# A change to a kernel

A Trainium2 kernel in raw Bass. Each change is traced through the code before it is run; then its result is given, and at the end why.

## The inputs

From the reference program:

~~~python
D_MODEL = 2048
BATCH = 1
SEQ = 512
DEPTH = 1
GRID_W = 64
HEAD_DIM = 128
MIX_WIDTH = D_MODEL
NA_WIDTH = MIX_WIDTH // 2
DA_WIDTH = MIX_WIDTH - NA_WIDTH
NA_HEADS = NA_WIDTH // HEAD_DIM
DA_HEADS = DA_WIDTH // HEAD_DIM
DA_QK_DIM = HEAD_DIM // 2
NA_WIN_ROWS_MAX = 8
NA_WIN_COLS = 16
T5_BUCKETS = 32
T5_MAX_DIST = 128
D_FF = -(-8 * D_MODEL // (3 * 256)) * 256
Q_BLOCK = 128
EPS = 1e-6
PROJ_WIDTH = 3 * NA_WIDTH + 2 * DA_HEADS * 2 * DA_QK_DIM + DA_WIDTH
kernel_name = "hybrid_na_diffattn_adaln_block"
_drawn_inputs = setup_inputs
def setup_inputs(seed: int = 0) -> dict:
    key = jax.random.key(seed)
    ks = jax.random.split(key, 20)
    f32 = jnp.float32
    D = D_MODEL
    nrm = lambda k, shape, s: jax.random.normal(k, shape, f32) * s
    return {
        "x": nrm(ks[0], (BATCH, SEQ, D), 1.0),
        "c": nrm(ks[1], (BATCH, D), 1.0),
        "w_ada": nrm(ks[2], (DEPTH, D, 6 * D), 0.5 * D ** -0.5),
        "b_ada": nrm(ks[3], (DEPTH, 6 * D), 0.01),
        "norm1_g": 1.0 + nrm(ks[4], (DEPTH, D), 0.02),
        "w_in": nrm(ks[5], (DEPTH, D, PROJ_WIDTH), D ** -0.5),
        "na_rpb": nrm(ks[6], (DEPTH, NA_HEADS, 2 * NA_WIN_ROWS_MAX - 1, 2 * NA_WIN_COLS - 1), 0.5),
        "na_out_g": 1.0 + nrm(ks[7], (DEPTH, NA_WIDTH), 0.02),
        "da_lambda": nrm(ks[8], (DEPTH, 4, DA_QK_DIM), 0.1),
        "da_subln_g": 1.0 + nrm(ks[9], (DEPTH, HEAD_DIM), 0.02),
        "t5_table": nrm(ks[10], (T5_BUCKETS, DA_HEADS), 0.5),
        "w_out": nrm(ks[11], (DEPTH, MIX_WIDTH, D), MIX_WIDTH ** -0.5),
        "norm2_g": 1.0 + nrm(ks[12], (DEPTH, D), 0.02),
        "w_gate": nrm(ks[13], (DEPTH, D, D_FF), D ** -0.5),
        "w_up": nrm(ks[14], (DEPTH, D, D_FF), D ** -0.5),
        "w_down": nrm(ks[15], (DEPTH, D_FF, D), D_FF ** -0.5),
        "final_g": 1.0 + nrm(ks[16], (D,), 0.02),
    }
def setup_inputs(seed=0):
    import zlib
    import numpy as np
    out = dict(_drawn_inputs(seed))
    spreads = {}
    factors = {'b_ada': 3.978,
     'norm1_g': 8.0,
     'na_out_g': 8.0,
     'da_lambda': 5.745,
     'da_subln_g': 8.0,
     't5_table': 2.825,
     'norm2_g': 8.0,
     'final_g': 2.906}
    for name, (base, spread) in spreads.items():
        noise = np.random.default_rng([zlib.crc32(name.encode()), seed]).standard_normal(out[name].shape)
        drawn = base * np.exp(spread * noise) if base else spread * noise
        out[name] = __import__('jax').numpy.asarray(drawn.astype(out[name].dtype))
    for name, factor in factors.items():
        out[name] = (out[name] * factor).astype(out[name].dtype)
    return out
~~~

## The kernel

This version passes the check below. Parts that the changes do not touch are left out, as marked.

~~~python
import math
from contextlib import ExitStack
import numpy as np
import concourse.bass as bass
from concourse import mybir
from concourse.alu_op_type import AluOpType as ALU
F32 = mybir.dt.float32
F32R = mybir.dt.float32r
ACT = mybir.ActivationFunctionType
AX = mybir.AxisListType
P = 128
D = 2048
S = 512
KT = D // P
QB = S // P
NH = 16
NAH = 8
# ... lines 18 to 32 left out
HALF = KT // 2
# ... lines 34 to 42 left out
EPS = 1e-6
LAM_INIT = 0.8 - 0.6 * math.exp(-0.3 * 0)
BIG = 1e30
LAG = 1
# ... lines 47 to 59 stand in the diff
STR0 = MLP0 + 4 * NPL
DOWN0 = STR0 + NF * FS
SHIFT = 4 * HALF
SD0 = DOWN0 + SHIFT
# ... lines 64 to 69 left out
GRP0 = NH + KT // 2
# ... lines 71 to 79 left out
def layer(nc, x, c, w_ada, b_ada, norm1_g, w_first, w_in, rpb, na_g, lam_p, sub_g, t5, w_out, norm2_g, w_gu, w_down,
          final_g, out):
    ctx = ExitStack()
    with ctx:
# ... lines 84 to 87 left out
        def bank(name):
            return ctx.enter_context(nc.psum_tensor(name, [P, S], F32))
        h_at = (nc.sbuf_base + 31) // 32 * 32
        H = sb("H", 2 * KT * S, F32R)
        H_hi, H_lo = H[:, 0:KT * S], H[:, KT * S:2 * KT * S]
# ... lines 93 to 97 left out
        raw = sb("raw", RAW_A * PW)
# ... lines 99 to 163 left out
        keys_d = nc.dram_tensor("keys_d", [NK, P, S], F32, kind="Internal")
        PS = ctx.enter_context(nc.psum_tensor("PS", [P, 2 * S], F32))
        Pb = [bank("P0"), PS[:, 0:S]]
        Sb = [PS[:, S:2 * S], bank("S1")]
# ... lines 168 to 174 stand in the diff
        used = sem("used")
        ada_in = [sem("ada_in0"), sem("ada_in1")]
        first_in = [sem(f"first_in{i}") for i in range(8)]
        first_dot, ada_dot, kept = sem("first_dot"), sem("ada_dot"), sem("kept")
# ... lines 179 to 228 left out
        def form_parts(slot):
# ... lines 230 to 233 left out
            return [h[:, c0:c0 + 4 * S].rearrange("p (k c) -> p k c", c=S)[:, :, HS:S] for h in (H_hi, H_lo)]
# ... lines 235 to 246 left out
        LAND = {"T2": T2, "T3": T3, "H": (H_hi, H_lo, H_f), "T1": T1}
# ... lines 248 to 265 left out
        def b1_part(j):
            return [a[:, j * S:(j + 4) * S].rearrange("p (k c) -> p k c", c=S)[:, :, 0:HS] for a in (H_hi, H_lo, H_f)]
        def b2_part(j):
            return [a[:, (HALF + j) * S:(HALF + j + 2) * S] for a in (H_hi, H_lo, H_f)]
# ... lines 270 to 278 left out
            if not shift:
                return landings(slot, f + GRP0)
            return 16 * f + (landings(slot, FT - 1 + GRP0) + 16 * ((1, 2)[slot % 2] * HALF + 1 - FT))
        T_DONE = 6 * HALF
        def stage(u):
# ... lines 284 to 290 stand in the diff
        LATE_SLOTS = (2, 3, 0, 1)
        def piece_no(p, w, each):
            return 4 * p + (HEAD0 + w) if each == 4 else 6 * p + w
        def pieces_of(p):
            return 4 if p < NK else 6
# ... lines 296 to 323 left out
        def ada_of(p, form):
            each, u0 = ADA[form]
# ... lines 326 to 328 left out
        def score_bank(kind, q, m):
            return Sb[q % 2] if kind == "na" else (Sb, Tb)[q % 2][m]
# ... lines 331 to 334 left out
        def _(sp):
            def load(slot, src, cols):
                sp.dma_start(raw[:, slot * PW:slot * PW + cols], src).then_inc(raw_in[slot], 16)
            def load_head(p, w, each):
                piece = w + 2 * (each == 4 and w >= 2)
                if isinstance(p, int) and p < FIRST:
                    half, c0 = piece % 2, (3 * p + piece // 2) * P
# ... lines 342 to 345 left out
                load(w, w_in[bass.ds(6 * p + (piece - 6 * FIRST), 1)].rearrange("a p n -> (a p) n"), PW)
# ... lines 347 to 351 left out
            def load_mod(i):
                if i >= 4:
                    sp.wait_ge(mod_dot, i - 3)
                row = 2 * KT * (1 - i // KT) + 2 * (i % KT)
                sp.dma_start(mod_rows[i % 4].rearrange("p (j c) -> p j c", j=2),
                             w_ada[row:row + 2].rearrange("j p c -> p j c")).then_inc(mod_in[i % 4], 16)
            def load_keys(k):
                if k >= 4:
                    sp.wait_ge(lo_done, k - 3)
# ... lines 361 to 364 left out
                rows = w_in[0:6 * (KA - FIRST)].rearrange("(h w) p c -> p h w c", w=6)
                sp.dma_start(blocks(raw[:, r0 + 2 * P:r0 + KA * P]), rows[:, :, 2 + k // HALF, c0:c0 + P])\
                    .then_inc(keys_in[k % 4], 16)
            def load_late(i):
                slot = LATE_SLOTS[i % 4]
                if i in (2, 3):
                    sp.wait_ge(lo_done, KT - 4 + i - 1)
                elif i >= 4:
                    sp.wait_ge(lo_done, KT + i - 3)
                load(slot, w_in[6 * (KA - FIRST + i // 2) + 2 + i % 2], PW)
# ... lines 375 to 377 left out
            for k in range(KT):
                load_mod(k)
                load_keys(k)
                if k == KT - 3:
# ... lines 382 to 391 stand in the diff
            sp.wait_ge(key_stored[0], 16)
            load_key(0)
            def load_na_bias(a):
                for r in range(GR):
                    src = bass.AP(rpb_d, PAD + r * RC - SUB, [[RR * RC, NAH], [1, TC], [RC, GR], [1, 4 * SUB]])
                    sp.dma_start(na_rows[r:P:GR], src[bass.ds(a, 1)].rearrange("a p r e -> (a p) r e"))\
# ... lines 398 to 400 left out
            def next_head(p, each, v, loads):
                if v < loads:
                    if loads > each and v >= each:
                        sp.wait_ge(k_out, p + 1)
                    else:
                        sp.wait_ge(lo_done, piece_no(p, v, each) + 1)
# ... lines 407 to 409 left out
            for s in range(4):
                sp.wait_ge(key_stored[s], 16 * len(range(s, NK, 4)))
# ... lines 412 to 428 left out
            head_loads(1, "na4", 4, 4, True)
            with sp.Fori(2, NAH) as p:
                head_loads(p, "na4", 4, 4, True)
            head_loads(NAH, "na4", 4, 4)
            with sp.Fori(NAH + 1, NK - 1) as p:
                head_loads(p, "da4", 4, 4)
            head_loads(NK - 1, "da4", 4, 6)
            with sp.Fori(NK, NH - 1) as p:
                head_loads(p, "da6", 6, 6)
            for w in range(RAW_B):
                sp.wait_ge(lo_done, 6 * (NH - 1) + w + 1)
                load(w, w_out[PAIR_SRC[w]], PW)
            for j in range(4):
                sp.wait_ge(lo_done, WO0 + j + 1)
# ... lines 443 to 446 left out
            sp.wait_ge(weighed, 4 * NH)
# ... lines 448 to 450 left out
            with sp.Fori(1, KT // 2 - 1) as i:
                for v in range(AO):
                    if v < 4:
                        sp.wait_ge(lo_done, 4 * i + (WO0 + v + 1))
# ... lines 455 to 457 left out
            for j in range(4):
                sp.wait_ge(lo_done, MLP0 - 4 + j + 1)
                load(j, w_gu[PAIR_SRC[j]], PW)
            with sp.Fori(1, NPL) as f:
                for j in range(4):
                    sp.wait_ge(lo_done, 4 * f + (MLP0 + j - 3))
# ... lines 464 to 466 left out
            for slot, j in ((0, 0), (2, 2), (3, 3), (1, 1)):
                sp.wait_ge(lo_done, STR0 - 4 + j + 1)
                load_form(NPL, slot)
            with sp.Fori(NPL + 1, FT) as f:
                sp.wait_ge(lo_done, split_no(f, "S3") - NF)
                load_form(f, 0)
                sp.wait_ge(lo_done, split_no(f, "S1") - NF)
# ... lines 474 to 476 left out
                sp.wait_ge(lo_done, split_no(f, "S4") - NF)
# ... lines 478 to 491 left out
            sp.wait_ge(lo_done, split_no(FT - 1, "S3"))
            load_plain(0, 0, 0, 0)
            sp.wait_ge(lo_done, split_no(FT - 1, "S1"))
# ... lines 495 to 497 left out
            sp.wait_ge(lo_done, split_no(FT - 1, "S4"))
            load_plain(0, 0, 1, 1)
            for q in range(4):
                sp.wait_ge(lo_done, down_no(0, 0, q) + 1)
                load_plain(0, 1, *ORDER[q])
            with sp.Fori(2, HALF) as i:
                for q in range(4):
                    sp.wait_ge(lo_done, down_no(0, i, q - 3))
                    load_plain(0, i, *BY_HALF[q])
            for q, slot in enumerate((3, 1, 0, 2)):
                sp.wait_ge(lo_done, SD0 - 3 + q)
# ... lines 509 to 511 left out
            with sp.Fori(1, HALF) as i:
                sp.wait_ge(lo_done, form_done(i, "S3"))
                load_block(i, 0)
                sp.wait_ge(lo_done, form_done(i, "S1"))
# ... lines 516 to 518 left out
                sp.wait_ge(lo_done, form_done(i, "S4"))
                load_block(i, 1)
            sp.wait_ge(lo_done, split_no(FT + HALF - 1, "S3", SHIFT))
            load_plain(1, 0, 0, 0)
            sp.wait_ge(lo_done, split_no(FT + HALF - 1, "S1", SHIFT))
# ... lines 524 to 526 left out
            sp.wait_ge(lo_done, split_no(FT + HALF - 1, "S4", SHIFT))
            load_plain(1, 0, 1, 1)
            with sp.Fori(1, HALF - 1) as i:
                for q in range(4):
                    sp.wait_ge(lo_done, down_no(1, i, q - 3))
                    load_plain(1, i, *ORDER[q])
            for q in (0, 2, 1, 3):
                sp.wait_ge(lo_done, down_no(1, HALF - 2, 2 if q == 1 else q) + 1)
# ... lines 535 to 540 left out
        def _(pe):
            def tile(bank, w, j, src_hi, src_lo, k, start, stop):
# ... lines 543 to 547 left out
            def piece(n, slot, bank, src_hi, src_lo, kts, last_k, between=()):
                pe.wait_ge(lo_done, n + 1)
                for j, k in enumerate(kts):
                    if j in between:
                        between[j]()
                    mm = tile(bank, w_parts(slot), j, src_hi, src_lo, k, k == 0, k == last_k)
                mm.then_inc(used, 1)
            def pair(n, banks, ready, between1=(), between2=()):
                for order, slots, n1, between in ((PAIR1, (0, 2), n, between1), (PAIR2, (1, 2), n + 2, between2)):
                    seen = set()
                    for i, (b, k) in enumerate(order):
                        if i in between:
                            between[i]()
                        if b not in seen:
                            pe.wait_ge(lo_done, n1 + b + 1)
# ... lines 563 to 568 left out
            def half_kts(h):
                return range(HALF * h, HALF * h + HALF)
# ... lines 571 to 601 left out
            def turn_v(a, kind):
# ... lines 603 to 605 left out
                for k in range(QB):
                    tr = pe.transpose(Mb[:, k * P:k * P + P], vT[:, k * P:k * P + P], ident[:, :])
                tr.then_inc(v_turned, 1)
            def turn_na(a, g):
# ... lines 610 to 617 left out
                for j, part in enumerate(parts):
                    tr = pe.transpose(Tb[g][:, j * P:j * P + P], part, ident[:, :])
                tr.then_inc(turned, 2)
            def weigh_na(a, g):
# ... lines 622 to 635 left out
                if g == 0:
                    part(3, Ob[:, 0:2 * P], P, first=True).then_inc(weighed, 2)
                    return
                part(2, Ob[:, P:3 * P], 3 * P)
                part(1, Ob[:, 2 * P:4 * P], 5 * P)
                part(0, blocks(Ob[:, :])[:, 0:4:3, :], 0, last=True).then_inc(weighed, 2)
            def turn_probs(a, k):
# ... lines 643 to 646 left out
                for q in range(QB):
                    tr = pe.transpose(Tb[k % 2][:, q * P:q * P + P], E0[q][:, k * P:k * P + P], ident[:, :])
                tr.then_inc(turned, 1)
            def weigh(a, k):
# ... lines 651 to 657 left out
                pe.matmul(Ob[:, :], V_hi[:, cols], hi, start=(k == 0), stop=False)
                pe.matmul(Ob[:, :], V_hi[:, cols], lo, start=False, stop=False)
                pe.matmul(Ob[:, :], V_lo[:, cols], hi, start=False, stop=(k == QB - 1)).then_inc(weighed, 1)
            def head_sum(a):
                pe.wait_ge(o_sq, a - (NAH - 1))
                pe.matmul(Mb[:, :], ones[:, :], sq[:, 0:S], start=True, stop=True).then_inc(o_sum, 1)
            def all_sum(n_added):
                pe.wait_ge(sq_added, n_added)
                pe.matmul(Mb[:, :], ones[:, :], sqacc[:, :], start=True, stop=True).then_inc(stat_made, 1)
            def head_piece(p, w, each, between=()):
                piece(piece_no(p, w, each), w % 2, Pb[(w // 2) % 2], H_hi, H_lo, half_kts(w % 2), KT - 1, between)
            def token_sum(n):
                pe.wait_ge(last_added, n)
                pe.matmul(Mb[:, :], ones[:, :], sqacc[:, :], start=True, stop=True).then_inc(stat_made, 1)
# ... lines 672 to 693 left out
            def da_step6(p, a, prev=False, na_sum=False):
                scores(a, "da", 0)
                scores(a, "da", 1)
                pe.wait_ge(v_out, p)
                head_piece(p, 0, 6, {2: lambda: head_sum(a - 1) if prev else None})
                scores(a, "da", 2)
                scores(a, "da", 3)
                head_piece(p, 1, 6)
                turn_v(a, "da")
                pe.wait_ge(k_out, p)
                head_piece(p, 2, 6)
                if na_sum:
                    pe.wait_ge(o_out, a)
                    pe.wait_ge(v_ready, a + 1)
                    all_sum(NAH)
                turn_probs(a, 0)
                head_piece(p, 3, 6, at_mid(turn_probs, a, 1))
                weigh(a, 0)
                turn_probs(a, 2)
                pe.wait_ge(q_out, p + 1)
                head_piece(p, 4, 6, {HALF // 2: lambda: (weigh(a, 1), turn_probs(a, 3))})
                weigh(a, 2)
                weigh(a, 3)
                if na_sum:
                    pe.wait_ge(log_made, 2)
                    head_piece(p, 5, 6, {2: lambda: (scores(p, "da", 0), scores(p, "da", 1)), 4: lambda: head_sum(a)})
                else:
                    head_piece(p, 5, 6, {2: lambda: head_sum(a)})
# ... lines 722 to 726 left out
            for k in SUM_PE:
                pe.wait_ge(sq_made, k + 1)
                pe.matmul(Mb[:, :], ones[:, :], sq1[k % 4], start=(k == SUM_PE[0]), stop=False).then_inc(sq_summed, 1)
            pe.wait_ge(sq_folded, len(SUM_DVE) - 1)
            pe.matmul(Mb[:, :], ones[:, :], rstd[:, :], start=False, stop=True).then_inc(sq_summed, 1)
# ... lines 732 to 734 left out
            for k in range(KT):
                pe.wait_ge(lo_done, k + 1)
                pe.wait_ge(h_ready, k + 1)
                for b in range(KA):
                    mm = tile(key_banks[b], w_parts(k % 2), b, H_hi, H_lo, k, k == 0, k == KT - 1)
                mm.then_inc(used, 1)
# ... lines 741 to 747 stand in the diff
            pe.wait_ge(key_out, NK)
            head_piece(0, 2, 4)
            head_piece(0, 3, 4)
            na_step4(1, 0)
            with pe.Fori(2, NAH + 1) as p:
                na_step4(p, p - 1)
            da_step4(NAH + 1, NAH, False)
# ... lines 755 to 762 stand in the diff
                pe.wait_ge(mix_ready_p, k + 1) if k < MIX_POOL else pe.wait_ge(mix_ready, k - MIX_POOL + 1)
            pe.wait_ge(v_out, NH)
            pe.wait_ge(k_out, NH)
            pair(WO0, (Pb[1], Pb[0]), mix_tile,
# ... lines 767 to 771 left out
            pe.wait_ge(turned_out, 4 * NH)
            with pe.Fori(1, KT // 2) as i:
                for b in range(2):
                    m = 2 * i + b
                    pe.wait_ge(x_new, m - 1)
                    for h in range(2):
                        piece(2 * m + (WO0 + h), h, Tb[b], H_hi, H_lo, half_kts(h), KT - 1)
            token_sum(1)
            pe.wait_ge(lo_done, MLP0 + 1)
            for i in range(10):
                pe.matmul(Pb[1][:, :], W_hi[:, 0:P], W_hi[:, 0:S], start=True, stop=True)
            pair(MLP0, Pb, lambda k: pe.wait_ge(mlp_ready, k + 1))
            with pe.Fori(1, NPL) as f:
                for g in range(2):
                    pe.wait_ge(f_made if g else gated, f)
                    for h in range(2):
                        piece(4 * f + (MLP0 + 2 * g + h), h, Pb[g], H_hi, H_lo, half_kts(h), KT - 1)
            def column(src, k0, c0, step):
                return [[a[:, (k0 + j) * step + c0:(k0 + j) * step + c0 + HS] for a in src[0:2]] for j in range(HALF)]
            Hs = (H_hi, H_lo)
            B11, B21, B22 = column(Hs, 0, 0, S), column(Hs, HALF, 0, S), column(Hs, HALF, HS, S)
            T1c, T2c, T3c, T4c = [column(t, 0, 0, HS) for t in (T1, T2, T3, T4)]
            def form(f, a, bank, rhs, start=True, reopen=False, low_first=False, shift=0):
                wh, wl = form_parts(FORM_SLOT[a])
                out = bank[:, 0:S].rearrange("p (w c) -> p w c", w=2)
                for part in ("lo", "hi") if low_first else ("hi", "lo"):
                    pe.wait_ge(hi_done if part == "hi" else lo_done, split_no(f, a, shift))
# ... lines 799 to 805 left out
            def product_set(f, first=False):
                pe.wait_ge(gated, NPL) if first else pe.wait_ge(c11_made, nth(f) - 1)
                form(f, "A11", Pb[0], B11, reopen=True)
# ... lines 809 to 813 left out
                form(f, "A22", Pb[1], T4c)
                if not first:
                    pe.wait_ge(u_made, 4 * f - (4 * NPL + 3))
                form(f, "S2", Tb[0], T2c)
                if not first:
                    pe.wait_ge(u_made, 4 * f - 4 * NPL)
                form(f, "S3", Sb[1], T3c)
                if not first:
                    pe.wait_ge(c12_made, 2 * f - 2 * NPL)
                form(f, "S1", Sb[0], T1c, reopen=True)
                pe.wait_ge(p1_kept, nth(f))
                form(f, "A12", Pb[0], B21, start=False, reopen=True, low_first=True)
                pe.wait_ge(c2_made, 2 * f - (2 * NPL - 2))
                form(f, "S4", Sb[0], B22, start=False, reopen=True)
            product_set(NPL, True)
            with pe.Fori(NPL + 1, FT) as f:
                product_set(f)
            def down_pair(c, i, banks, banks_free, where, order=ORDER, f_wait=None):
                for q, (h, b) in enumerate(order):
# ... lines 833 to 837 left out
                    pe.wait_ge(lo_done, down_no(c, i, q) + 1)
# ... lines 839 to 848 left out
            OM = (Ob, Mb)
# ... lines 850 to 852 left out
            down_pair(0, 1, Tb, lambda b: pe.wait_ge(u_made, 4 * FS - 3), EARLY, BY_HALF)
            pe.wait_ge(f_ready, 2 * PH + len(MOVED))
            with pe.Fori(1, HALF // 2) as j:
                down_pair(0, 2 * j, OM, added(2 * j, KT), LATE, BY_HALF)
                down_pair(0, 2 * j + 1, Tb, added(2 * j + 1, KT), LATE, BY_HALF)
            def down_set(f, first=False):
# ... lines 859 to 861 left out
                form(f, "A11", Pb[0], B11, reopen=True, shift=SHIFT)
# ... lines 863 to 865 left out
                form(f, "A22", Pb[1], T4c, shift=SHIFT)
# ... lines 867 to 869 left out
                form(f, "S2", Tb[0], T2c, shift=SHIFT)
                pe.wait_ge(u_made, 4 * f - 4 * NPL)
                form(f, "S3", Sb[1], T3c, shift=SHIFT)
                pe.wait_ge(c12_made, 2 * f - 2 * NPL)
                form(f, "S1", Sb[0], T1c, reopen=True, shift=SHIFT)
# ... lines 875 to 877 left out
                form(f, "A12", Pb[0], B21, start=False, reopen=True, low_first=True, shift=SHIFT)
                pe.wait_ge(c2_made, 2 * f - (2 * NPL - 2))
                form(f, "S4", Sb[0], B22, start=False, reopen=True, shift=SHIFT)
            down_set(FT, True)
            with pe.Fori(FT + 1, FT + HALF) as f:
                down_set(f)
            down_pair(1, 0, OM, lambda b: pe.wait_ge(x_new, 2 * KT + 2 * HALF - 2), EARLY, f_wait="last")
            down_pair(1, 1, Tb, lambda b: pe.wait_ge(x_new, 3 * KT), EARLY)
            with pe.Fori(1, HALF // 2 - 1) as j:
                down_pair(1, 2 * j, OM, added(2 * j, 3 * KT), EARLY)
                down_pair(1, 2 * j + 1, Tb, added(2 * j + 1, 3 * KT), EARLY)
            down_pair(1, HALF - 2, OM, added(HALF - 2, 3 * KT), EARLY)
            down_pair(1, HALF - 1, Tb, added(HALF - 1, 3 * KT), EARLY, BY_TILE)
            token_sum(2)
        @block.scalar
        def _(act):
# ... lines 894 to 914 left out
            def take_v4(p, kind):
                if kind == "na":
                    last = NSUB - 1
                    dst, src = key_subs(vT, False), key_subs(Pb[1][:, :], True)
# ... lines 919 to 921 left out
                else:
                    take_out(p, 3, 4, (vT, Pb[1][:, :]), v_out, 1.0)
            def take_turned_na(a, g):
# ... lines 925 to 927 left out
                act.activation(PN_hi[:, g * S:g * S + S], Tb[g][:, :], ACT.Copy).then_inc(t_high, 2)
            def take_turned(a, k):
# ... lines 930 to 932 left out
                act.activation(PT[k % 2][0], Tb[k % 2][:, :], ACT.Copy).then_inc(t_high, 1)
            def take_v_high(a):
                act.wait_ge(v_turned, a + 1)
                act.activation(V_hi, Mb[:, :], ACT.Copy).then_inc(v_high, 1)
            def o_square(a):
                act.wait_ge(weighed, 4 * a + 4)
                act.activation(sq[:, 0:S], Ob[:, :], ACT.Square).then_inc(o_sq, 1)
            def inverse_root(width, log_sem, n, done):
                act.activation(root[:, :], Mb[:, :], ACT.Ln, bias=eps[:, 0:1], scale=1.0 / width).then_inc(log_sem, 1)
# ... lines 942 to 995 left out
            def da_step6(p, a, prev=False, na_sum=False):
                split_head(p, 1, 6)
                if prev:
                    o_square(a - 1)
                exp(a, "da", 0)
                if prev:
                    o_rooted(a - 1)
                exp(a, "da", 1)
                split_head(p, 2, 6)
                exp(a, "da", 2)
                exp(a, "da", 3)
                split_head(p, 3, 6)
                take_q(p, 6, "da")
                take_v_high(a)
                split_head(p, 4, 6)
                take_turned(a, 0)
                if na_sum:
                    all_root(2, NAH * P)
                take_turned(a, 1)
                split_head(p, 5, 6)
                take_out(p, 3, 6, (k_hi, Pb[1][:, :]), k_high, 1.0)
                take_turned(a, 2)
                take_turned(a, 3)
                split(WO0, 0, 0, landings(0, p + 1)) if na_sum else split_head(p + 1, 0, 6)
                if na_sum:
                    o_square(a)
                    act.wait_ge(lo_done, WO0)
                    act.wait_ge(na_scaled, NAH)
                    act.wait_ge(used, WO0 - 1)
                    for k in range(4):
                        mix_high(k)
                    o_rooted(a)
                    split(WO0 + 1, 2, 1, landings(1, NH), slot_free=0)
                    for k in range(4, HALF):
                        mix_high(k)
                else:
                    o_square(a)
                    o_rooted(a)
                take_out(p, 5, 6, (vT, Pb[0][:, :]), v_out, 1.0)
            def mix_high(k):
                act.activation(H_hi[:, k * S:k * S + S], X[:, k * S:k * S + S], ACT.Copy).then_inc(mix_hi, 1)
# ... lines 1037 to 1054 left out
            for k in range(KT):
# ... lines 1056 to 1060 left out
                act.wait_ge(xn_made, k + 1)
                act.activation(H_hi[:, k * S:k * S + S], X[:, k * S:k * S + S], ACT.Copy).then_inc(h_hi, 1)
            def split_late(i):
                split(KT + i, i % 2, LATE_SLOTS[i % 4], 16 * (i // 4 + 1))
            def take_early_key(e):
# ... lines 1066 to 1072 stand in the diff
                    .then_inc(shift_hi, 1)
            split_late(0)
            take_early_key(0)
            split_late(1)
# ... lines 1077 to 1085 left out
            for j in range(KB - 1):
# ... lines 1087 to 1089 left out
                take_early_key(KA + j)
# ... lines 1091 to 1097 left out
            take_early_key(NK - 1)
# ... lines 1099 to 1107 left out
            with act.Fori(2, NAH) as p:
                na_step4(p, "na", p - 1)
            na_step4(NAH, "da", NAH - 1)
            da_step4(NAH + 1, NAH, False)
            with act.Fori(NAH + 2, NK - 1) as p:
# ... lines 1113 to 1120 stand in the diff
                if j == 4:
                    i, j = i + 1, 0
                split(4 * i + (WO0 + j), j % 2 if slot is None else slot, j, landings(j, i + NH),
                      slot_free=slot_free)
# ... lines 1125 to 1135 left out
            act.wait_ge(o_out, NH - 1)
# ... lines 1137 to 1145 left out
            act.wait_ge(o_out, NH)
            mix_high(KT - 1)
            with act.Fori(1, KT // 2) as i:
# ... lines 1149 to 1152 left out
            for k in range(KT):
                act.wait_ge(t_made, k + 1)
                act.activation(H_hi[:, k * S:k * S + S], E0[k % 4], ACT.Identity, bias=mod[:, 3 * KT + k:3 * KT + k + 1])\
# ... lines 1156 to 1160 left out
            def t_high_half(u):
                for i, t in enumerate((T1, T3, T2, T4)):
# ... lines 1163 to 1173 left out
            act.activation(gate, Pb[0][:, :], ACT.Silu).then_inc(gated, 1)
            for f in range(1, NPL):
# ... lines 1176 to 1181 left out
                act.activation(gate, Pb[0][:, :], ACT.Silu).then_inc(gated, 1)
# ... lines 1183 to 1187 left out
            def keep_p1(f, first):
# ... lines 1189 to 1191 left out
                act.activation(p1s, Pb[0][:, 0:S], ACT.Copy).then_inc(p1_kept, 1)
            def keep_11(f):
                act.wait_ge(used, form_no(f, 6))
                act.wait_ge(f_made, f)
                act.activation(gate_a, Pb[0][:, HS:S], ACT.Copy).then_inc(b_kept, 1)
# ... lines 1197 to 1217 left out
            with act.Fori(NPL + 1, FT - 1) as f:
# ... lines 1219 to 1234 left out
            def t_high_down(u):
                for i, t in enumerate((T1, T3, T2, T4)):
# ... lines 1237 to 1272 left out
            def keep_p1_down(f):
                act.wait_ge(used, form_no(f, 1, SHIFT))
                act.wait_ge(c12_made, 2 * f - 2 * NPL)
                act.activation(p1s, Pb[0][:, 0:S], ACT.Copy).then_inc(p1_kept, 1)
# ... lines 1277 to 1317 left out
        def _(dve):
            def split(n, slot, raw_slot, cols=PW):
                dve.wait_ge(hi_done, n + 1)
                hi, lo = w_parts(slot)
                dve.tensor_tensor(lo[:, 0:cols], raw[:, raw_slot * PW:raw_slot * PW + cols], hi[:, 0:cols].bitcast(F32),
                                  ALU.subtract).then_inc(lo_done, 1)
# ... lines 1324 to 1329 left out
            def ada(p, form, v):
                u, _ = ada_of(p, form)
                if v == 0:
                    dve.wait_ge(kept, p)
                dve.wait_ge(ada_in[v % 2], 8 * u + 16 * (v // 2 + 1))
                dot(adar[:, (v % 2) * 1024:(v % 2) * 1024 + 1024], v, ada_dot)
# ... lines 1336 to 1382 left out
            def take_v(a):
                dve.wait_ge(v_high, a + 1)
                dve.tensor_tensor(V_lo, Mb[:, :], V_hi.bitcast(F32), ALU.subtract).then_inc(v_ready, 1)
            def turned_low(a, k):
                dve.wait_ge(t_high, 4 * a + (k + 1))
                hi, lo = PT[k % 2]
                dve.tensor_tensor(lo, Tb[k % 2][:, :], hi.bitcast(F32), ALU.subtract).then_inc(turned_out, 1)
            def turned_low_na(a, g):
                dve.wait_ge(t_high, 4 * a + 2 * g + 2)
                at = slice(g * S, g * S + S)
                dve.tensor_tensor(PN_lo[:, at], Tb[g][:, :], PN_hi[:, at].bitcast(F32), ALU.subtract).then_inc(turned_out, 2)
            def q_low(a, bank, kind):
                dve.wait_ge(q_high, a + 1)
                if kind == "na":
                    lo, q, hi = q_tiles(q_lo[:, :], False), q_tiles(bank[:, :], True), q_tiles(q_hi.bitcast(F32), False)
                else:
                    lo, q, hi = blocks(q_lo[:, :]), backwards(bank[:, :]), blocks(q_hi.bitcast(F32))
# ... lines 1400 to 1403 left out
            def take_o(a, kind):
                if kind == "na":
                    dve.wait_ge(weighed, 4 * a + 4)
                    dst = X[:, bass.ds(a * S, S)].rearrange("p (r c) -> p r c", r=GR)
                    dve.tensor_copy(dst, Ob[:, :].rearrange("p (c r) -> p r c", r=GR)[:, ::-1, ::-1]).then_inc(o_out, 1)
# ... lines 1409 to 1411 left out
                dve.scalar_tensor_tensor(dst, backwards(Ob[:, :]), gsub[:, 0:1], backwards(rstd[:, :]), ALU.mult, ALU.mult)\
# ... lines 1413 to 1426 left out
            def na_step4(p, a, pkind):
# ... lines 1428 to 1430 left out
                ada(p, "na4", 0)
# ... lines 1432 to 1437 left out
                ada(p, "na4", 1)
                q_low(p, Pb[0], pkind)
# ... lines 1440 to 1442 left out
                ada(p, "na4", 2)
                turned_low_na(a, 1)
                ada(p, "na4", 3)
                split_head(p + 1, 0, 4)
                take_o(a, "na")
                ada(p, "na4", 4)
                ada(p, "na4", 5)
                keep(p, "na4")
            def da_step4(p, a, prev, following=4):
# ... lines 1452 to 1460 left out
                normalise(a, "da", 2)
                bias_scores(a, "da", 3)
                take_v(a)
                split_head(p, 3, 4)
# ... lines 1465 to 1477 stand in the diff
                split_head(p, 1, 6)
                bias_scores(a, "da", 1)
                normalise(a, "da", 0)
                bias_scores(a, "da", 2)
                split_head(p, 2, 6)
                normalise(a, "da", 1)
                if prev:
                    take_o(a - 1, "da")
                bias_scores(a, "da", 3)
                split_head(p, 3, 6)
                normalise(a, "da", 2)
                normalise(a, "da", 3)
                take_v(a)
                ada(p, "da6", 0)
                ada(p, "da6", 1)
                split_head(p, 4, 6)
                turned_low(a, 0)
                turned_low(a, 1)
                ada(p, "da6", 2)
                q_low(p, Pb[0], "da")
                split_head(p, 5, 6)
                ada(p, "da6", 3)
# ... lines 1500 to 1510 stand in the diff
                p, a = NH - 1, NH - 2
                bias_scores(a, "da", 0)
                split_head(p, 1, 6)
                bias_scores(a, "da", 1)
# ... lines 1515 to 1525 left out
                q_low(p, Pb[0], "da")
# ... lines 1527 to 1531 left out
                k_low(p, Pb[1][:, :])
# ... lines 1533 to 1556 left out
            for i, k in enumerate(SUM_DVE[2:]):
# ... lines 1558 to 1564 left out
            def mod_row(i):
                dve.wait_ge(mod_in[i % 4], 16 * (i // 4 + 1))
                col = KT + i if i < KT else i - KT
                dve.tensor_tensor_reduce(mod_rows[i % 4], mod_rows[i % 4], csb[:, :], 1.0, 0.0, ALU.mult, ALU.add,
                                         modp[:, col:col + 1]).then_inc(mod_dot, 1)
# ... lines 1570 to 1577 left out
            def h_low(k):
                dve.wait_ge(h_hi, k + 1)
                dve.tensor_tensor(H_lo[:, k * S:k * S + S], X[:, k * S:k * S + S],
                                  H_hi[:, k * S:k * S + S].bitcast(F32), ALU.subtract).then_inc(h_ready, 1)
            def split_keys(k):
# ... lines 1583 to 1585 left out
                dve.tensor_tensor(lo, raw[:, r0:r0 + PW], hi.bitcast(F32), ALU.subtract).then_inc(lo_done, 1)
            mod_row(0)
# ... lines 1588 to 1590 left out
            for k in range(KT):
                split_keys(k)
                h_low(k)
                if k + 1 < KT:
                    mod_row(k + 1)
                    scale_column(k + 1)
                    scale_x(k + 1)
            def split_late(i):
                split(KT + i, i % 2, LATE_SLOTS[i % 4])
            def shift_low(k):
                dve.wait_ge(shift_hi, k + 1)
                dve.scalar_tensor_tensor(H_lo[:, k * S:k * S + S], X[:, k * S:k * S + S], mod[:, k:k + 1],
                                         H_hi[:, k * S:k * S + S].bitcast(F32), ALU.add, ALU.subtract)\
# ... lines 1604 to 1612 stand in the diff
            for m in range(2):
                dve.tensor_tensor_reduce(lams[:, 128 * m:128 * m + 64], lams[:, 128 * m:128 * m + 64], lams[:, 128 * m + 64:128 * m + 128],
                                         1.0, 0.0, ALU.mult, ALU.add, ldot[:, m:m + 1]).then_inc(lam_dot, 1)
            dve.tensor_scalar(gsub[:, :], gsub[:, :], 1.0 - LAM_INIT, None, ALU.mult).then_inc(kept, 1)
# ... lines 1617 to 1630 left out
            q_low(0, Pb[0], "na")
# ... lines 1632 to 1634 left out
            with dve.Fori(2, NAH) as p:
                na_step4(p, p - 1, "na")
            na_step4(NAH, NAH - 1, "da")
            da_step4(NAH + 1, NAH, False)
            with dve.Fori(NAH + 2, NK - 1) as p:
# ... lines 1640 to 1647 stand in the diff
            def mix_low(k):
                dve.wait_ge(mix_hi, k + 1)
                dve.tensor_tensor(H_lo[:, k * S:k * S + S], X[:, k * S:k * S + S],
                                  H_hi[:, k * S:k * S + S].bitcast(F32), ALU.subtract).then_inc(mix_ready, 1)
# ... lines 1652 to 1672 left out
            def update_x(m, bank, g0, n_used):
                dve.wait_ge(used, n_used)
                xm = X[:, bass.ds(m * S, S)]
                dve.scalar_tensor_tensor(xm, bank[:, :], mod[:, bass.ds(m + g0, 1)], xm, ALU.mult, ALU.add)\
                    .then_inc(x_new, 1)
            dve.wait_ge(xb_in[0], 16)
            update_x(0, Pb[1], 2 * KT, WO0 + 3)
            update_x(1, Pb[0], 2 * KT, WO0 + 4)
            def out_pair(i):
# ... lines 1682 to 1696 left out
                update_x(2 * i, Tb[0], 2 * KT, n + 2)
# ... lines 1698 to 1718 left out
                update_x(2 * i + 1, Tb[1], 2 * KT, n + 4)
            out_pair(1)
            with dve.Fori(2, KT // 2 - 1) as i:
# ... lines 1722 to 1736 left out
            def h2_low(k):
                dve.wait_ge(h2_hi, k + 1)
                dve.scalar_tensor_tensor(H_lo[:, k * S:k * S + S], E0[k % 4], mod[:, 3 * KT + k:3 * KT + k + 1],
                                         H_hi[:, k * S:k * S + S].bitcast(F32), ALU.add, ALU.subtract)\
# ... lines 1741 to 1751 left out
            def make_t(u):
                s0 = 6 * u
                half = slice(u * HS, u * HS + HS)
                for i, (dst, k) in enumerate(((Ea, u), (Eb, u + HALF))):
                    at = slice(k * S, k * S + S)
                    dve.tensor_tensor(dst, H_hi[:, at].bitcast(F32), H_lo[:, at].bitcast(F32), ALU.add).then_inc(t_step, 1)
# ... lines 1758 to 1766 left out
            def t_low(u):
                half = slice(u * HS, u * HS + HS)
                for i, (hi, lo, full) in enumerate((T1, T3, T2, T4)):
                    dve.wait_ge(t_hi, 4 * u + i + 1)
                    dve.tensor_tensor(lo[:, half], full[:, half], hi[:, half].bitcast(F32), ALU.subtract).then_inc(t_lo, 1)
            def split_form(f, a, shift=0):
                dve.wait_ge(hi_done, split_no(f, a, shift))
                hi, lo = form_parts(FORM_SLOT[a])
                dve.tensor_tensor(lo, raw_form(FORM_RAW[a]), hi.bitcast(F32), ALU.subtract).then_inc(lo_done, 1)
# ... lines 1776 to 1792 left out
            dve.tensor_tensor(ftile, gate, Pb[1][:, :], ALU.mult).then_inc(f_made, 1)
            for f in range(1, NPL):
# ... lines 1795 to 1810 left out
                dve.tensor_tensor(ftile, gate, Pb[1][:, :], ALU.mult).then_inc(f_made, 1)
            def halves(ap):
                return ap.rearrange("p (w c) -> p w c", w=2)
            def u_2(f, shift=0):
                dve.wait_ge(used, form_no(f, 3, shift))
                dve.wait_ge(p1_kept, nth(f))
                dve.tensor_tensor(p1s, Tb[0][:, 0:S], p1s, ALU.subtract).then_inc(u_made, 1)
# ... lines 1818 to 1820 left out
            def u_3a(f, shift=0):
                dve.wait_ge(used, form_no(f, 4, shift))
                dve.wait_ge(u_made, 4 * f - (4 * NPL - 2))
                dve.tensor_tensor(u3, u2, Sb[1][:, 0:HS], ALU.subtract).then_inc(u_made, 1)
            def u_3b(f):
                dve.wait_ge(u_made, 4 * f - (4 * NPL - 3))
                dve.tensor_tensor(u3, u3, Sb[1][:, HS:S], ALU.subtract).then_inc(u_made, 1)
# ... lines 1828 to 1836 left out
            def c_11(f):
                dve.wait_ge(b_kept, nth(f))
                dve.tensor_tensor(gate_a, gate_a, Pb[0][:, 0:HS], ALU.add).then_inc(c11_made, 1)
            def c_12a(f):
                dve.wait_ge(used, form_no(f, 7))
                dve.wait_ge(u_made, 4 * f - (4 * NPL - 4))
                dve.tensor_tensor(gate_b, Sb[0][:, 0:HS], u2, ALU.subtract).then_inc(c12_made, 1)
            def c_12b(f):
                dve.wait_ge(c12_made, 2 * f - (2 * NPL - 1))
                dve.tensor_tensor(gate_b, gate_b, Sb[0][:, HS:S], ALU.add).then_inc(c12_made, 1)
# ... lines 1847 to 1896 left out
            def add_down(c, i, b, order=ORDER):
                q = max(n for n in range(4) if order[n][1] == b)
                bank = Tb[b] if isinstance(i, int) and i % 2 else (Ob, Mb)[b]
# ... lines 1900 to 1976 left out
            def x_11a(f):
                dve.wait_ge(used, form_no(f, 6, SHIFT))
                add_x(x_part(f, 0, 0), Pb[0][:, 0:HS], f, 0).then_inc(b_kept, 1)
            def x_11b(f):
                dve.wait_ge(b_kept, nth(f))
                add_x(x_part(f, 0, 0), Pb[0][:, HS:S], f, 0).then_inc(c11_made, 1)
            def x_12a(f):
                dve.wait_ge(used, form_no(f, 7, SHIFT))
                add_x(x_part(f, 0, 1), Sb[0][:, 0:HS], f, 0).then_inc(c12_made, 1)
            def c_12(f):
                dve.wait_ge(u_made, 4 * f - (4 * NPL - 4))
                dve.wait_ge(x_new, 2 * f + (2 * KT - 2 * FT))
                dve.tensor_tensor(gate_b, Sb[0][:, HS:S], u2, ALU.subtract).then_inc(c12_made, 1)
# ... lines 1990 to 2249 left out
~~~

## The check

Each version is built for the chip and then run in the instruction-level simulator with its race detector on. The run must end, and the outputs must be finite and agree with the reference within bounds. A version can fail by a data race, a semaphore race, a deadlock, NaN or inf, wrong values, a read of memory that it has not written, or a refusal by the build. The simulator fills memory that was never written with NaN and refuses most reads of bytes that still belong to an earlier tile.

## Change 1, to the kernel above

~~~diff
--- before.py
+++ after.py
@@ -47,13 +47,14 @@
 BW = 2 * (NAH - 1) * GW
 RAW_A, RAW_B = 6, 4
 FIRST = 2
-KA, KB = 8, 5
+KA, KB = 8, 6
+ROWS = (2, 1, 1, 2, 1, 1, 2, 1, 1, 2, 1, 1)
 NK = KA + KB
 HEAD0 = KT + 2 * KB
 WO0 = 6 * NH
 assert HEAD0 + 4 * NK == 6 * NK
 AO = 8
-ADA = {"na4": (6, -6), "da4": (2, 48 - 2 * (NAH + 1)), "da6": (8, 56 - 8 * NK)}
+ADA = {"na4": (6, -6), "da4": (4, 48 - 4 * (NAH + 1)), "da6": (4, 48 - 4 * (NAH + 1))}
 ADA_O = 72
 MIX_POOL = 12
 MLP0 = WO0 + 2 * KT
@@ -168,7 +169,7 @@
         Tb = [bank("T0"), bank("T1")]
         Ob = bank("O")
         Mb = bank("M")
-        key_banks = (Pb[1], Pb[0], Sb[0], Sb[1], Tb[0], Tb[1], Ob, Mb)
+        key_banks = (Pb[0], Pb[1], Sb[0], Sb[1], Tb[0], Tb[1], Ob, Mb)
         c_banks = (Sb[0], Sb[1], Tb[0], Tb[1])
         raw_in = [sem(f"raw_in{i}") for i in range(RAW_A)]
         hi_done, lo_done = sem("hi_done"), sem("lo_done")
@@ -284,7 +285,7 @@
             e = (tail, gf)[u % 2]
             return e[:, 0:2 * S]
         def landings(slot, group):
-            return 16 * group + 16 * (3, 3, 4, 4, 1 - NK, 1 - NK)[slot]
+            return 16 * group + 16 * (4, 4, 4, 4, 1 - NK, 1 - NK)[slot]
         SUM_PE = (5, 7, 9, 11, 13, 15)
         SUM_DVE = tuple(k for k in range(KT) if k not in SUM_PE)
         KEY_SLOTS = (0, 1, 4, 5)
@@ -382,10 +383,11 @@
                     sp.wait_ge(tab_out, 64)
                     load_late(0)
                     load_late(1)
-            for i in range(HALF):
-                load_mod(KT + 2 * i)
-                load_mod(KT + 2 * i + 1)
-                load_late(2 + i)
+            for i in range(2 * KB):
+                for r in range(ROWS[i]):
+                    load_mod(KT + sum(ROWS[:i]) + r)
+                if i + 2 < 2 * KB:
+                    load_late(2 + i)
             for w in range(4):
                 sp.wait_ge(lo_done, HEAD0 - 4 + w + 1)
                 load_head(0, w, 4)
@@ -741,7 +743,7 @@
             for j in range(KB):
                 pe.wait_ge(key_out, j + 1 if j < 2 else KA + j - 1)
                 for h in range(2):
-                    piece(KT + 2 * j + h, h, Pb[(j + 1) % 2], H_hi, H_lo, half_kts(h), KT - 1)
+                    piece(KT + 2 * j + h, h, Pb[j % 2], H_hi, H_lo, half_kts(h), KT - 1)
             pe.wait_ge(key_out, NK - 1)
             for h in range(2):
                 head_piece(0, h, 4, {j: lambda k=k: pe.wait_ge(h_shifted, k + 1) for j, k in enumerate(half_kts(h))})
@@ -755,8 +757,6 @@
             with pe.Fori(NAH + 2, NK) as p:
                 da_step4(p, p - 1, True)
             da_step6(NK, NK - 1, prev=True)
-            with pe.Fori(NK + 1, NH - 1) as p:
-                da_step6(p, p - 1)
             da_step6(NH - 1, NH - 2, na_sum=True)
             last = NH - 1
             def mix_tile(k):
@@ -1066,7 +1066,7 @@
                 act.wait_ge(used, KT if e < KA else KT + 2 * (e - KA) + 2)
                 if e >= 4:
                     act.wait_ge(key_stored[e % 4], 16 * (e // 4))
-                bank = key_banks[e] if e < KA else Pb[(e - KA + 1) % 2]
+                bank = key_banks[e] if e < KA else Pb[(e - KA) % 2]
                 act.activation(*key_views("na" if e < NAH else "da", key_stage[e % 4], bank[:, :]), ACT.Copy).then_inc(key_out, 1)
             def shift_high(k):
                 act.activation(H_hi[:, k * S:k * S + S], X[:, k * S:k * S + S], ACT.Identity, bias=mod[:, k:k + 1])\
@@ -1113,8 +1113,6 @@
                 da_step4(p, p - 1, True)
             da_step4(NK - 1, NK - 2, True, 6)
             da_step6(NK, NK - 1, prev=True)
-            with act.Fori(NK + 1, NH - 1) as p:
-                da_step6(p, p - 1)
             da_step6(NH - 1, NH - 2, na_sum=True)
             last = NH - 1
             def split_out(i, j, slot=None, slot_free=2):
@@ -1465,13 +1463,15 @@
                 normalise(a, "da", 3)
                 q_low(p, Pb[0], "da")
                 k_low(p, key_land)
+                ada(p, "da4", 0)
                 turned_low(a, 0)
                 turned_low(a, 1)
                 split_head(p + 1, 0, following)
                 turned_low(a, 2)
+                ada(p, "da4", 1)
                 turned_low(a, 3)
-                ada(p, "da4", 0)
-                ada(p, "da4", 1)
+                ada(p, "da4", 2)
+                ada(p, "da4", 3)
                 keep(p, "da4")
             def da_step6(p, a, prev=False):
                 bias_scores(a, "da", 0)
@@ -1500,11 +1500,7 @@
                 turned_low(a, 2)
                 k_low(p, Pb[1][:, :])
                 turned_low(a, 3)
-                ada(p, "da6", 4)
-                ada(p, "da6", 5)
                 split_head(p + 1, 0, 6)
-                ada(p, "da6", 6)
-                ada(p, "da6", 7)
                 keep(p, "da6")
                 take_o(a, "da")
             def last_step():
@@ -1604,9 +1600,8 @@
                     .then_inc(h_shifted, 1)
             for i in range(2 * KB):
                 split_late(i)
-                if i < HALF:
-                    mod_row(KT + 2 * i)
-                    mod_row(KT + 2 * i + 1)
+                for r in range(ROWS[i]):
+                    mod_row(KT + sum(ROWS[:i]) + r)
             dve.wait_ge(mod_dot, 2 * KT)
             dve.tensor_tensor(mod[:, 0:KT], modp[:, 0:KT], bT[:, 0:KT], ALU.add).then_inc(shift_ready, 1)
             dve.wait_ge(shift_ready, 1)
@@ -1640,8 +1635,6 @@
                 da_step4(p, p - 1, True)
             da_step4(NK - 1, NK - 2, True, 6)
             da_step6(NK, NK - 1, prev=True)
-            with dve.Fori(NK + 1, NH - 1) as p:
-                da_step6(p, p - 1)
             last_step()
             last = NH - 1
             heads_kept = NH - 1
~~~

### Trace

1. The hunks in order.
- Constants: KB 5→6 gives NK 13→14 and HEAD0 26→28. `ROWS` is new. ADA changes for "da4" and "da6".
- `key_banks`: Pb[0] and Pb[1] swap.
- `landings`: the offsets of raw_in slots 0 and 1 go from 3 to 4.
- SP: the late loop runs 12 trips, mod rows follow ROWS, and late loads follow.
- PE: late key pieces use Pb[j % 2].
- PE, ACT and DVE each drop the `Fori(NK + 1, NH - 1)` loop.
- ACT: `take_early_key` uses the matching bank.
- DVE `da_step4`: four ada dots instead of two, two of them moved earlier.
- DVE `da_step6`: ada 4 to 7 are dropped.
- DVE: the late loop uses ROWS.

2. Constants. `assert HEAD0 + 4 * NK == 6 * NK` gives 28 + 56 = 84 = 6·14, which holds. piece_no for head 14 with six pieces starts at 84. Head 13 with four pieces starts at 52 + 28 = 80 and ends at 83. The numbering is contiguous.

3. Ada units. "na4" covers heads 1 to 8, which are units 0 to 47. "da4" has base 48 − 36 = 12: head 9 starts at 48 and head 13 at 64, so five heads of four end at 67. "da6" covers only head 14: 4·14 + 12 = 68, ending at 71. The total is 72 = ADA_O. In `8 * u + 16 * (v // 2 + 1)` every u is even, so each of the two ada_in semaphores has counted u/2 loads. The count closes. The bodies of `ada_of`, `keep` and the ada loads in `head_loads` are left out.

4. Can the earlier `ada(p, "da4", 0)` starve? By then DVE has executed split_head 1, 2 and 3 of p, and `k_low(p, key_land)` comes before it too. The printed SP waits for v < 4 are `piece_no(p, v, each) + 1`, which are met. For head 13 with six loads, v = 4 and 5 wait `k_out, p + 1`, also produced before ada 0. No cycle shows.

5. Removed loops. Old trips were Fori(14, 15), one head. New bounds would be Fori(15, 15), which is empty. `da_step6(NK, NK - 1)` is now head 14 and the last step is head 15. SP's `Fori(NK, NH - 1)` makes one trip, p = 14, so loads and users agree.

6. Key banks. Piece j = 0 writes Pb[0] after key_out 1, and key 0 was in Pb[0]. Piece j = 1 writes Pb[1] after key_out 2, and key 1 was there. j = 2 waits 9, which is key 8 (late 0) read from Pb[0]. j = 5 waits 12, which is key 11 (late 3) from Pb[1]. Head 0 pieces 0 and 1 write Pb[0] after `key_out, NK - 1` = 13, meaning key 12 (late 4) out of Pb[0]. Pieces 2 and 3 write Pb[1] after 14, meaning key 13 (late 5). The swap is right, and it was needed because KB became even.

7. Mod rows. ROWS sums to 4·(2+1+1) = 16, so rows 16 to 31 are each loaded and dotted once. `load_mod(31)` waits mod_dot ≥ 28. DVE reaches 28 after twelve of these rows. The cumulative counts are 2, 3, 4, 6, 7, 8, 10, 11, 12, so that is after split_late(8).

8. Late loads. `load_late(0)` and `(1)` precede the loop, and trips i = 0 to 9 issue late 2 to 11. LATE_SLOTS[i % 4] = (2, 3, 0, 1) gives slot 2: 0, 4, 8; slot 3: 1, 5, 9; slot 0: 2, 6, 10; slot 1: 3, 7, 11. Late 10 waits lo_done ≥ KT + 10 − 3 = 23, which is the split of late 6, the previous holder of slot 0. Late 11 waits 24, the split of late 7. Source row for late 10 is 6·(6+5) + 2 = 68, head 13's key piece. These close.

9. Landings. Each of slots 0 to 3 has three late loads and then head 0's, so landings(slot, 0) = 64 fits everywhere. Slots 4 and 5 first land at group 14: 16·14 + 16·(1 − 14) = 16. The counts close.

10. Who frees the slots for head 0? The unchanged lines are
`sp.wait_ge(lo_done, HEAD0 - 4 + w + 1)`
`load_head(0, w, 4)`.
Before the change w = 0 waited 23, after late 6 in slot 0, the last late use of slot 0. w = 1 waited 24 (late 7, slot 1), w = 2 waited 25 (late 8, slot 2), and w = 3 waited 26 (late 9, slot 3). The alignment depended on 2·KB = 10.

11. After the change w = 0 waits 28 − 4 + 1 = 25. lo_done 25 means KT + 9 splits, so late 8, in slot 2, is done. The last tenant of slot 0 is late 10, whose split raises lo_done to 27. w = 1 waits 26 (late 9, slot 3), while slot 1 holds late 11 until 28. w = 2 waits 27 and w = 3 waits 28, which are late enough for slots 2 and 3.

12. Does load_head(0, w) really target slot w? The general branch is `load(w, ...)`. The branch for p < FIRST is partly left out. The old waits match slot w one by one, and the steady state `piece_no(p, v, each) + 1` frees piece v for the next piece v. The old landing offsets (3, 3, 4, 4) also fit a head 0 load in each slot. A remapping in the unseen lines is not indicated.

13. Can another wait order SP after late 10? Its last waits before the head loads are for load_mod(30) and load_mod(31): mod_dot 27 and 28, reached at DVE's trips 7 and 8. Neither covers split_late(10). ACT and DVE read slot 0 for late 10 afterwards: ACT makes the high part, and DVE's `raw[...] - hi` reads raw again before lo_done 27. Nothing printed makes SP wait for them.

14. Consequence. Head 0's piece 0 DMA writes raw slot 0 with no order against late 10's two readers. It is not ordered after late 10's own DMA write either. The Trainium skill's DMA page says that two DMAs through one engine are not ordered and only the completion semaphore orders them, and SP has not waited on late 10's. Slot 1 repeats this with late 11. As a second symptom, raw_in[0] may collect increments of both DMAs while ACT waits for 48. The same page warns against two DMAs in flight on one semaphore.

15. Ranking. The bank swap, landing offsets, ADA ranges and ROWS close. The head 0 reload threshold is short by two splits for slots 0 and 1, because late loads now end on slots 0 and 1 instead of 2 and 3. The missing order holds on every schedule. The overwrite of raw slot 0 against late 10 is the primary fault, and the semaphore ambiguity on raw_in[0] comes from the same place. The forecast is a data race on raw, first at slot 0.

Verdict before the run: it fails with a data race (chance of passing: 7 in 100).

### Result

The version failed with a data race.

~~~text
RaceCondition: Single-core race (core 0)
WRITE(raw) without proper synchronization with prior op WRITE(raw) that updates raw_in0 to 48, but this WRITE only waited on raw_in0 >= 32. Both are SDMA packets (numbered per (queue, engine) ring, over the whole run, in the order their producers registered them): prior is packets on HWDGE queue of SP (qSPDynamicHW) engines 0,1,2,3,4,5,6,7,8,9,10,11,12,13,14,15 (#79 on engine 0); current is packets on HWDGE queue of SP (qSPDynamicHW) engines 0,1,2,3,4,5,6,7,8,9,10,11,12,13,14,15 (#85 on engine 0): same ring (engine 0), but no packet from #79 up to (not including) #85 carries DMB or WB, and a b [cut]
Prior Instruction I-191 :  SP DMACopy wait:S[lo_done]>=23 out=[dt.float32@raw_set:[[6144, 128], [1, 1024]]] in=[dt.float32@in_w_in_set+8912896:[[1024, 128], [1, 1024]]] queue=qSPDynamicHW mode=Copy oob_is_err=True cce_op=AluOpType.bypass single_packet=False ant_dge_precooked=True  update:S[raw_in0]+=16
Current Instruction I-203 :  SP DMACopy wait:S[lo_done]>=25 out=[dt.float32@raw_set:[[6144, 128], [128, 8], [1, 128]]] in=[dt.float32@in_w_first_set:[[768, 128], [98304, 8], [1, 128]]] queue=qSPDynamicHW mode=Copy oob_is_err=True cce_op=AluOpType.bypass single_packet=False ant_dge_precooked=True  update:S[raw_in0]+=16
~~~

## Trying a fix

Steps 10 to 14 found it: I-191 is late 10 (`lo_done` 23, row 68, `raw_in0` to 48), I-203 head 0's piece 0 at 25. The message is cut at "a b". Slots 0 to 3 need 27, 28, 25, 26; enumerating `LATE_SLOTS` supplies them.

~~~diff
--- before.py
+++ after.py
@@ -389,6 +389,6 @@
                 if i + 2 < 2 * KB:
                     load_late(2 + i)
-            for w in range(4):
-                sp.wait_ge(lo_done, HEAD0 - 4 + w + 1)
+            for q, w in enumerate(LATE_SLOTS):
+                sp.wait_ge(lo_done, HEAD0 - 4 + q + 1)
                 load_head(0, w, 4)
             sp.wait_ge(key_stored[0], 16)
~~~

Each head 0 load now waits for the second reader of its slot's last late piece, at 25 to 28 in slot order 2, 3, 0, 1. Those splits need no head 0 data, so no cycle appears, and the landing counts stay at 64. The remaining risk is a fault hidden behind the race, likeliest in the unprinted ada loads or `keep` for the new "da4" and "da6" ranges. Chance of passing: 70 in 100.

The patched version passed the check.

The run confirms that waits of 27 and 28 for slots 0 and 1 close the race, with no second fault behind it in the simulator; the patched version was not run on a chip. The patch cures the fault: each reload follows the last split of its own slot. Head 0's loads are now issued in slot order 2, 3, 0, 1, and no part of the change is given up. The forecast's worry about `keep` and the unprinted ada loads did not come true.

## Why change 1 failed

The rule is in the Trainium skill's DMA page and the message: a shared ring by itself does not order two writes; the second needs a wait that follows the first one's completion. Here that wait is `lo_done` 27, which comes after late 10's split has waited for `raw_in0` 48. Before the change HEAD0 was 26 and the last late pieces in slots 0, 1, 2, 3 were 6, 7, 8, 9, so the old waits matched them. A chip could be harmed: head 0's weights can replace late 10's before its split reads them (not run).

The trace in hindsight. The forecast was right. Step 11 decided it and holds, and step 8's threshold and source row for late 10 agree with the message.

Step 12 rested on the left-out part of `load_head` for p < FIRST; I-203, from `w_first` into raw at offset 0 with raw_in0, settles it for w = 0. For w = 1 to 3 the patch still rests on those left-out lines, and only the passing run supports them. Steps 3 and 4 leaned on left-out ada loads and `keep`; the patched version's pass supports them in the simulator. Slot 1 with late 11, the second case in step 14, is not named by the message, and the patched version covers it with wait 28.

To carry over. When a count of pieces rotating over slots changes, recompute which piece last holds each slot, and check that the next phase's reload of that slot waits until that piece has landed and been read, especially where the slot order is not 0, 1, 2, 3.
